# A change to a kernel

A Trainium2 kernel in raw Bass. Each change is traced through the code before it is run; then its result is given, and at the end why.

## The inputs

From the reference program:

~~~python
D_MODEL = 1024
BATCH = 1
SEQ = 256
DEPTH = 2
CHUNK = 64
Q_BLOCK = 128
EPS = 1e-6
N_EVEN = (DEPTH + 1) // 2
N_ODD = DEPTH // 2
A_HEADS = 8
A_NOPE = 64
A_ROPE = 32
A_V = 64
A_Q_LORA = 256
A_KV_LORA = 128
A_THETA = 10000.0
B_HEADS = 8
B_DH = 64
B_LEFT_CHUNKS = 8
B_BAND = B_LEFT_CHUNKS + 1
B_REL_CLIP = 128
EVEN_IN = A_Q_LORA + A_KV_LORA + A_ROPE + 3 * B_HEADS * B_DH
EVEN_MIX = A_HEADS * A_V + B_HEADS * B_DH
C_HEADS = 8
C_DH = 64
C_ROPE = C_DH // 4
ROPE_THETA = 500000.0
C_MIX = C_HEADS * 2 * C_DH
FF_DENSE = 2752
N_EXPERTS = 8
TOP_K = 2
FF_EXPERT = 3584
kernel_name = 'hybrid_mla_band_diffattn_moe_trunk'
_drawn_inputs = setup_inputs
def setup_inputs(seed: int = 0) -> dict:
    key = jax.random.key(seed)
    ks = iter(jax.random.split(key, 40))
    nrm = lambda shape, scale: jax.random.normal(next(ks), shape, jnp.float32) * scale
    gain = lambda shape: 1.0 + nrm(shape, 0.1)
    d = D_MODEL
    x = nrm((BATCH, SEQ, d), 1.0)
    positions = (jax.random.randint(next(ks), (BATCH, 1), 0, 8192, dtype=jnp.int32)
                 + jnp.arange(SEQ, dtype=jnp.int32)[None, :])
    return {
        'x': x,
        'positions': positions,
        'ev_norm_mix': gain((N_EVEN, d)),
        'ev_w_in': nrm((N_EVEN, d, EVEN_IN), d ** -0.5),
        'ev_g_cq': gain((N_EVEN, A_Q_LORA)),
        'ev_g_ckv': gain((N_EVEN, A_KV_LORA)),
        'ev_w_uq': nrm((N_EVEN, A_Q_LORA, A_HEADS, A_NOPE + A_ROPE), A_Q_LORA ** -0.5),
        'ev_w_ukv': nrm((N_EVEN, A_KV_LORA, A_HEADS, A_NOPE + A_V), A_KV_LORA ** -0.5),
        'ev_a_qnorm': gain((N_EVEN, A_NOPE + A_ROPE)),
        'ev_a_knorm': gain((N_EVEN, A_NOPE + A_ROPE)),
        'ev_b_qnorm': gain((N_EVEN, B_DH)),
        'ev_b_knorm': gain((N_EVEN, B_DH)),
        'ev_b_rel_bias': nrm((N_EVEN, B_HEADS, 2 * B_REL_CLIP + 1), 0.5),
        'ev_w_out': nrm((N_EVEN, EVEN_MIX, d), EVEN_MIX ** -0.5),
        'ev_norm_ff': gain((N_EVEN, d)),
        'ev_ff_gate': nrm((N_EVEN, d, FF_DENSE), d ** -0.5),
        'ev_ff_up': nrm((N_EVEN, d, FF_DENSE), d ** -0.5),
        'ev_ff_down': nrm((N_EVEN, FF_DENSE, d), FF_DENSE ** -0.5),
        'od_norm_mix': gain((N_ODD, d)),
        'od_w_qkv': nrm((N_ODD, d, 3 * C_MIX), d ** -0.5),
        'od_c_qnorm': gain((N_ODD, C_DH)),
        'od_c_knorm': gain((N_ODD, C_DH)),
        'od_lam_q1': nrm((N_ODD, C_DH), 0.1),
        'od_lam_k1': nrm((N_ODD, C_DH), 0.1),
        'od_lam_q2': nrm((N_ODD, C_DH), 0.1),
        'od_lam_k2': nrm((N_ODD, C_DH), 0.1),
        'od_c_subnorm': gain((N_ODD, 2 * C_DH)),
        'od_w_out': nrm((N_ODD, C_MIX, d), C_MIX ** -0.5),
        'od_norm_ff': gain((N_ODD, d)),
        'od_router': nrm((N_ODD, d, N_EXPERTS), d ** -0.5),
        'od_ex_gate': nrm((N_ODD, N_EXPERTS, d, FF_EXPERT), d ** -0.5),
        'od_ex_up': nrm((N_ODD, N_EXPERTS, d, FF_EXPERT), d ** -0.5),
        'od_ex_down': nrm((N_ODD, N_EXPERTS, FF_EXPERT, d), FF_EXPERT ** -0.5),
    }
def setup_inputs(seed=0):
    import zlib
    import numpy as np
    out = dict(_drawn_inputs(seed))
    spreads = {}
    factors = {'od_lam_k1': 8.0, 'od_lam_k2': 6.587}
    for name, (base, spread) in spreads.items():
        noise = np.random.default_rng([zlib.crc32(name.encode()), seed]).standard_normal(out[name].shape)
        drawn = base * np.exp(spread * noise) if base else spread * noise
        out[name] = __import__('jax').numpy.asarray(drawn.astype(out[name].dtype))
    for name, factor in factors.items():
        out[name] = (out[name] * factor).astype(out[name].dtype)
    return out
~~~

## The kernel

This version passes the check below. Parts that the changes do not touch are left out, as marked.

~~~python
import math
from contextlib import ExitStack
import numpy as np
import concourse.bass as bass
from concourse import mybir
F32 = mybir.dt.float32
F32R = mybir.dt.float32r
I32 = mybir.dt.int32
ALU = mybir.AluOpType
ACT = mybir.ActivationFunctionType
AX = mybir.AxisListType
P = 128
D = 1024
T = 256
TT = T // P
# ... lines 16 to 21 left out
B_HEADS, B_DH, B_CLIP = 8, 64, 128
EVEN_IN = A_QL + A_KVL + A_ROPE + 3 * B_HEADS * B_DH
# ... lines 24 to 26 left out
O_BK = O_BQ + B_HEADS * B_DH
O_BV = O_BK + B_HEADS * B_DH
# ... lines 29 to 35 left out
RAW = 7
SPLIT = 3
UNIT = 2048
# ... lines 39 to 113 left out
def trunk(nc, w, out):
    with ExitStack() as ctx:
# ... lines 116 to 120 left out
        raw = sb("raw", [P, RAW, UNIT])
        w_hi = sb("w_hi", [P, SPLIT, UNIT], F32R)
        w_lo = sb("w_lo", [P, SPLIT, UNIT], F32R)
        h = sb("h", [P, TT, D])
        xT_hi = sb("xT_hi", [P, DC, T], F32R)
        xT_lo = sb("xT_lo", [P, DC, T], F32R)
        hT_hi = sb("hT_hi", [P, 4, T], F32R)
        hT_lo = sb("hT_lo", [P, 4, T], F32R)
# ... lines 129 to 133 left out
        mask = sb("mask", [P, 384])
# ... lines 135 to 166 left out
        with ExitStack() as dense_stage:
            work = dense_stage.enter_context(nc.sbuf_tensor("work", [P, WORK], F32))
# ... lines 169 to 188 left out
        tail = raw[:, NARROW:RAW, :].rearrange("p a b -> p (a b)")
# ... lines 190 to 193 left out
        bias = carve(work, 9024, B_HEADS, T)
        S0 = 7
        s0 = carve(work, 11072, S0, 384)
        qta, kta = carve(tail, 0, A_HEADS, T), carve(tail, 2048, A_HEADS, T)
        qtb, ktb = carve(tail, 4096, B_HEADS // 2, T), carve(tail, 5120, B_HEADS // 2, T)
        pt0 = carve(work, 7488, 2, 384)
        bias_rev = carve(tail, 0, B_HEADS, T)
        rel = carve(work, 5440, 384)[0:B_HEADS, :]
        sq_c = carve(work, 11072, TT, O_BQ)
        sq_b = carve(work, 11072, TT, 2 * B_HEADS * B_DH)
# ... lines 204 to 206 left out
        hT = carve(xs_flat, 0, DC, T)
# ... lines 208 to 214 left out
        qtc, ktc = carve(work, 6144, C_HEADS, T), carve(work, 8192, C_HEADS, T)
# ... lines 216 to 224 left out
        rel_scratch = nc.dram_tensor("rel_scratch", (B_HEADS, 384), F32, kind="Internal").ap()
# ... lines 226 to 238 left out
        hi_ready = sem("hi_ready")
        lo_ready = sem("lo_ready")
        unit_used = sem("unit_used")
# ... lines 242 to 247 left out
        rel_landed = sem("rel_landed")
        rel_extended = sem("rel_extended")
        rel_stored = sem("rel_stored")
        bias_landed = sem("bias_landed")
# ... lines 252 to 264 left out
        first_hi = sem("first_hi")
        first_lo = sem("first_lo")
# ... lines 267 to 280 left out
        up_vec = sem("up_vec")
# ... lines 282 to 345 left out
        def side(j):
            return slice(j % 2 * P, (j % 2 + 1) * P)
# ... lines 348 to 375 left out
        def _(sp):
# ... lines 377 to 410 left out
            for n in range(DENSE):
                if n == 0:
                    for c, done in enumerate((first_landed, landed[0])):
                        dst = raw[:, 0, c * UNIT // 2:(c + 1) * UNIT // 2].rearrange("p (k n) -> p k n", k=2)
                        sp.dma_start(dst, w_in[:, 2 * c:2 * c + 2, 0:N]).then_inc(done, 16)
                    continue
                if n == 3:
                    other_gains()
                if before(n) is not None:
                    sp.wait_ge(lo_ready, before(n) + 1)
                elif raw_of(n) >= NARROW:
                    sp.wait_ge(pv_done, A_HEADS + B_HEADS)
                for (r, a, m), src in zip(pieces(n), rows(n)):
                    k = src.shape[1]
                    dst = raw[0:r, raw_of(n), a:a + m].rearrange("p (k n) -> p k n", k=k)
                    sp.dma_start(dst, src).then_inc(landed[raw_of(n)], 16)
            def load_expert(i, e):
                for q, (kind, j, u) in enumerate(EXPERT):
                    sp.wait_ge(lo_ready, i * len(EXPERT) + DENSE + q - RAW + 1)
# ... lines 430 to 435 left out
                    dst = raw[:, r, :].rearrange("p (k n) -> p k n", k=2 if kind == "down" else 4)
# ... lines 437 to 450 left out
            for n in range(4):
                nn, t = divmod(n, 2)
                v = slice(nn * N, (nn + 1) * N)
# ... lines 454 to 457 left out
        def _(pool):
# ... lines 459 to 462 left out
            pool.memset(mask[:, :], 0.0).then_inc(pool_chain, 1)
            pool.wait_ge(pool_chain, 3)
            pool.affine_select(out=ident[:, :], in_=ident[:, :], compare_op=ALU.not_equal, fill=1.0,
                               base=0, pattern=[[-1, P]], channel_multiplier=1).then_inc(consts_ready, 1)
            pool.affine_select(out=tri[:, :], in_=tri[:, :], compare_op=ALU.is_gt, fill=0.0,
                               base=0, pattern=[[1, P]], channel_multiplier=-1).then_inc(consts_ready, 1)
            pool.memset(mask[0:CHUNK, CHUNK:P], NEG).then_inc(consts_ready, 1)
            pool.memset(mask[0:CHUNK, 384 - CHUNK:384], NEG).then_inc(consts_ready, 1)
            pool.memset(ones[:, :], 1.0).then_inc(consts_ready, 1)
            for f in range(NF):
                pool.memset(freq[:, f:f + 1], float(FREQ[f])).then_inc(consts_ready, 1)
            pool.iota(slots_i[:, :], pattern=[[1, P]], base=0, channel_multiplier=0).then_inc(consts_ready, 1)
        n_consts = 6 + NF + 1
        @block.scalar
        def _(act):
            chain = [0]
            def link(ins):
                chain[0] += 1
                ins.then_inc(act_chain, 1)
# ... lines 482 to 487 stand in the diff
                for m, name in enumerate(("od_c_qnorm", "od_c_knorm")):
                    act.dma_start(gc_rot[:, m, :], w[name][0, 0:C_ROPE].partition_broadcast(P)).then_inc(rows_landed, 16)
                for m, name in enumerate(("od_lam_q1", "od_lam_k1", "od_lam_q2", "od_lam_k2")):
                    act.dma_start(lamv[:, m, :], w[name][0].partition_broadcast(P)).then_inc(rows_landed, 16)
                act.dma_start(router[:, :, :], w["od_router"][0].rearrange("(k p) e -> p k e", p=P)).then_inc(rows_landed, 16)
            done = [0]
            def split_to(end):
                for n in range(done[0], min(end, DENSE)):
                    if n == 0:
                        act.wait_ge(first_landed, 16)
                        act.activation(w_hi[:, 0, 0:UNIT // 2], raw[:, 0, 0:UNIT // 2], ACT.Copy).then_inc(first_hi, 1)
                        act.wait_ge(landed[0], 16)
                        act.activation(w_hi[:, 0, UNIT // 2:UNIT], raw[:, 0, UNIT // 2:UNIT], ACT.Copy).then_inc(hi_ready, 1)
                        continue
                    act.wait_ge(landed[raw_of(n)], 16 * landings(n))
                    if n >= SPLIT:
                        act.wait_ge(unit_used, n - SPLIT + 1)
                    for r, a, m in pieces(n):
                        ins = act.activation(w_hi[0:r, n % SPLIT, a:a + m], raw[0:r, raw_of(n), a:a + m], ACT.Copy)
                    ins.then_inc(hi_ready, 1)
                done[0] = max(done[0], end)
# ... lines 509 to 524 left out
            def norm_roots(k):
                act.wait_ge(act_chain, chain[0])
                act.activation(root[:, 2 * k:2 * k + TT], ssq[:, 2 * k:2 * k + TT], ACT.Sqrt,
                               scale=1.0 / D, bias=eps[:, 0:1]).then_inc(root_ready, 1)
            def project(kind, layer, u, total, chunks):
                for j in chunks:
                    a, m = cols(j, total)
                    n = AT[kind, j, 1]
                    split_to(n + SPLIT + 1 if kind != "in" else min(n + SPLIT + 1, AT["out0", 0, 0]))
# ... lines 534 to 541 left out
            def exponentials(u, unit, s, slot):
                act.wait_ge(max_ready, unit + 1)
                act.activation(s[:, slot, 0:P], s[:, slot, 0:P], ACT.Exp,
                               bias=negmax[:, u, 0:1], accum_out=psum_l[:, u, 0:1])
                act.activation(s[:, slot, P:384], s[:, slot, P:384], ACT.Exp,
                               bias=negmax[:, u, 1:2], accum_out=psum_l[:, u, 1:2]).then_inc(exp_done, 1)
            def turn_p(head, pt):
                act.wait_ge(p_psum, head + 1)
                if head >= 2:
                    act.wait_ge(pv_done, head - 1)
                act.activation(pt[:, head % 2, :], ps[:, 2 + head % 2, 0:384], ACT.Copy).then_inc(p_turned, 1)
            def turn_y(layer, half):
                for t in range(TT):
                    f = 2 * half + t
                    act.wait_ge(yT_psum, 4 * layer + f + 1)
                    scale = 1.0 if layer == 0 else gcol[:, G_SUB:G_SUB + 1]
                    act.activation(xT_hi[:, 4 * half:4 * half + 4, t * P:(t + 1) * P], blocks(f), ACT.Copy,
                                   scale=scale).then_inc(yT_hi, 1)
            act.wait_ge(consts_ready, 1)
            load_root_table()
            norm_part(0, 0)
            norm_part(0, 1)
            split_to(1)
# ... lines 565 to 571 stand in the diff
            norm_roots(0)
            split_to(SPLIT)
            load_rows()
            act.wait_ge(angles_ready, 1)
            act.activation(trig[:, :, :, :], turns[:, :, :, :], ACT.Sin).then_inc(trig_ready, 1)
            project("in", 0, u0, EVEN_IN, [0])
            act.wait_ge(proj_vec[0], 1)
            act.wait_ge(proj_act[0], 1)
            act.activation(sq_c, u0[:, :, 0:O_BQ], ACT.Square).then_inc(u_squared, 1)
            act.wait_ge(u_sums, 1)
            act.activation(rs[:, 0:2], ss[:, 0:2], ACT.Sqrt, scale=1.0 / A_QL, bias=eps[:, 0:1])
            act.activation(rs[:, 2:4], ss[:, 2:4], ACT.Sqrt, scale=1.0 / A_KVL, bias=eps[:, 0:1])
            act.activation(rs[:, 4:6], ss[:, 4:6], ACT.Sqrt, scale=1.0 / A_ROPE, bias=eps[:, 0:1]).then_inc(u_roots, 1)
            for t in range(TT):
                parts(4 + t, cT(hT_hi, t), 3 * P)
            project("in", 0, u0, EVEN_IN, range(1, UP_AFTER))
            act.wait_ge(unit_used, AT["uq", 0, 0] + 1)
            for t in range(TT):
                for m, (a, n) in enumerate(((0, 512), (512, 256))):
                    act.activation(qa[:, t, a:a + n], ps[:, 2 * t + m, 0:n], ACT.Copy).then_inc(up_act, 1)
            split_to(AT["ukv", 0, 0] + SPLIT + 1)
# ... lines 593 to 597 left out
            split_to(AT["in", UP_AFTER, 0] + SPLIT + 1)
            act.wait_ge(a_sums, 1)
            act.activation(rs[:, 0:32], ss[:, 0:32], ACT.Sqrt, scale=1.0 / A_NOPE, bias=eps[:, 0:1])
            act.activation(rs[:, 32:48], ss[:, 32:48], ACT.Sqrt, scale=1.0 / A_ROPE, bias=eps[:, 0:1]).then_inc(a_roots, 1)
# ... lines 602 to 606 left out
            act.activation(rs[:, 48:80], ss[:, 48:80], ACT.Sqrt, scale=1.0 / B_DH, bias=eps[:, 0:1]).then_inc(u_roots, 1)
# ... lines 608 to 616 left out
            for i in range(A_HEADS + B_HEADS + TURN_LAG):
                if i in (4, 7, 10):
                    split_to(out0 + i // 3)
                if i < A_HEADS + B_HEADS:
# ... lines 621 to 625 left out
            split_to(WIDE_FROM + SPLIT - 1)
# ... lines 627 to 634 left out
            split_to(WIDE_FROM + SPLIT)
            for j in range(FCH + 1):
                for t in range(TT):
                    if j < FCH:
                        split_to(AT["gate", j, t] + SPLIT + 1)
# ... lines 640 to 647 left out
                if j < FCH:
# ... lines 649 to 656 left out
                    split_to(AT["up", j, 1] + SPLIT + 1)
            last_down = AT["qkv", 0, 0] - 1
            split_to(last_down + SPLIT)
# ... lines 660 to 667 left out
            split_to(last_down + SPLIT + 1)
            for m in range(2):
# ... lines 670 to 675 left out
                act.activation(part_groups(rs, m), part_groups(ss, m), ACT.Sqrt, scale=1.0 / C_DH, bias=eps[:, 0:1]).then_inc(u_roots, 1)
# ... lines 677 to 683 left out
            def output_roots(half):
                act.wait_ge(o_sums, half + 1)
                act.activation(half_heads(rs, half), half_heads(ss, half), ACT.Sqrt, scale=1.0 / (2 * C_DH), bias=eps[:, 0:1]).then_inc(o_roots, 1)
            for i in range(C_HEADS + TURN_LAG):
                if i < C_HEADS:
                    for m in range(2):
                        exponentials(2 * i + m, A_HEADS + B_HEADS + 2 * i + m, s1, (2 * i + m) % S1)
# ... lines 691 to 694 left out
                if i >= TURN_LAG:
                    turn_p(A_HEADS + B_HEADS + i - TURN_LAG, pt1)
# ... lines 697 to 701 left out
            split_to(DENSE)
            def split_unit(i, q):
# ... lines 704 to 706 left out
                act.activation(w_hi[:, (DENSE + q) % SPLIT, :], raw[:, r, :], ACT.Copy).then_inc(hi_ready, 1)
            def gathered_hi(p, half):
                act.wait_ge(gather_psum, 4 * p + 2 * half + 1)
                bank = GATHER_BANK[2 * half]
                act.activation(xT_hi[:, 4 * half:4 * half + 4, :], ps[:, bank:bank + 2, :].rearrange("p b (c n) -> p (b c) n", n=T),
                               ACT.Copy).then_inc(x_hi_ready, 1)
            def gathered_lo(p, half):
                act.wait_ge(gather_psum, 4 * p + 2 * half + 2)
                bank = GATHER_BANK[2 * half + 1]
                act.activation(xT_lo[:, 4 * half:4 * half + 4, :], ps[:, bank:bank + 2, :].rearrange("p b (c n) -> p (b c) n", n=T),
# ... lines 717 to 773 left out
            for half in range(2):
                act.wait_ge(gather_psum, half + 1)
                bank = FIRST_BANK[2 * half]
                act.activation(xT_hi[:, 4 * half:4 * half + 4, :], ps[:, bank:bank + 2, :].rearrange("p b (c n) -> p (b c) n", n=T),
# ... lines 778 to 781 left out
            act.activation(xT_lo[:, 4:8, :], ps[:, bank:bank + 2, :].rearrange("p b (c n) -> p (b c) n", n=T), ACT.Copy).then_inc(x_lo_ready, 1)
# ... lines 783 to 796 left out
            outputs(E - 1)
            def spare(n):
                with act.If(n_over > n):
                    turn_selection(PAIRS + n + 1)
                    for half in range(2):
                        act.wait_ge(gather_psum, 4 * (PAIRS + n) + 2 * half + 1)
                        act.activation(xT_hi[:, 4 * half:4 * half + 4, 0:P], blocks(2 * half), ACT.Copy).then_inc(x_hi_ready, 1)
                    for q in range(SPLIT):
                        split_unit(E + n, q)
                    expert(E + n, False, 0, False, False)
                    outputs(E + n)
                    if n + 1 < SPARE:
                        spare(n + 1)
                    act.nop()
            spare(0)
        @block.vector
        def _(dve):
            chain = [0]
            def link(ins):
# ... lines 816 to 832 stand in the diff
                                                w_hi[0:r, n % SPLIT, a:a + m].bitcast(F32), ALU.subtract)
                    ins.then_inc(lo_ready, 1)
                done[0] = max(done[0], end)
            def scale(c, bank, n, first):
                dve.tensor_tensor(scaled[:, c % 2, 0:n * P].rearrange("p (a b) -> p a b", b=P), blocks(bank, n),
                                  gains(first, n, P), ALU.mult).then_inc(scaled_ready, 1)
            def low_part(c, lo, hi, n=4):
                dve.wait_ge(scaled_ready, c + 1)
                dve.wait_ge(parts_hi, c + 1)
                return dve.tensor_tensor(lo, scaled[:, c % 2, 0:n * P].rearrange("p (a b) -> p a b", b=P),
                                         hi.bitcast(F32), ALU.subtract)
            def norm_scale(k, first, c, f):
                t, half = quarter(f)
                dve.wait_ge(xT_psum, 4 * k + f + 1)
                if f >= 2:
                    dve.wait_ge(xT_ready, 4 * k + f - 1)
                scale(c + f, f, 4, first + 4 * half)
            def norm_low(c, f):
                t, half = quarter(f)
                v = (slice(None), slice(4 * half, 4 * half + 4), slice(t * P, (t + 1) * P))
                low_part(c + f, xT_lo[v], xT_hi[v]).then_inc(xT_ready, 1)
            def norm_reciprocals(k):
                dve.wait_ge(root_ready, k + 1)
                dve.reciprocal(rstd[:, 2 * k:2 * k + TT], root[:, 2 * k:2 * k + TT]).then_inc(rstd_ready, 1)
            def add_quarter(stage, f, last):
# ... lines 858 to 862 left out
                v = slice(half * N, (half + 1) * N)
                dve.tensor_tensor(h[:, t, v], h[:, t, v], ps[:, 4 + TT * t + half, :], ALU.add).then_inc(h_ready, 1)
            def add_and_norm(stage, last, k, first, c):
# ... lines 866 to 874 left out
                split_to(last + SPLIT)
                norm_scale(k, first, c, 3)
                norm_low(c, 3)
                norm_reciprocals(k)
# ... lines 879 to 884 left out
            def project(kind, layer, u, total, chunks):
                for j in chunks:
                    n = AT[kind, j, 1]
                    split_to(n + SPLIT + 1 if kind != "in" else min(n + SPLIT + 1, AT["out0", 0, 0]))
# ... lines 889 to 896 left out
            def rotate(x1, x2, cos, sin, tmp):
# ... lines 898 to 901 left out
                dve.tensor_tensor(x1, tmp[0], tmp[1], ALU.subtract)
                link(dve.tensor_tensor(x2, tmp[2], tmp[3], ALU.add))
# ... lines 904 to 906 left out
            def scores(u, unit, s, slot, factor, added, slot_head):
# ... lines 908 to 910 left out
                for a, n, rows in added:
                    ins = dve.scalar_tensor_tensor(out=s[:, slot, a:a + n], in0=ps[:, score_bank(unit), a:a + n], scalar=factor,
                                                   in1=rows, op0=ALU.mult, op1=ALU.add)
                ins.then_inc(scores_read, 1)
                dve.wait_ge(scores_read, unit + 1)
                dve.tensor_reduce(negmax[:, u, 0:1], s[:, slot, 0:P], AX.X, ALU.max, negate=True)
                dve.tensor_reduce(negmax[:, u, 1:2], s[:, slot, P:384], AX.X, ALU.max, negate=True).then_inc(max_ready, 1)
            def low_y(layer, half):
                for t in range(TT):
                    f = 2 * half + t
                    v = (slice(None), slice(4 * half, 4 * half + 4), slice(t * P, (t + 1) * P))
                    dve.wait_ge(yT_hi, 4 * layer + f + 1)
                    if layer == 0:
                        ins = dve.tensor_tensor(xT_lo[v], blocks(f), xT_hi[v].bitcast(F32), ALU.subtract)
                    else:
                        ins = dve.scalar_tensor_tensor(out=xT_lo[v], in0=blocks(f), scalar=gcol[:, G_SUB:G_SUB + 1],
                                                       in1=xT_hi[v].bitcast(F32), op0=ALU.mult, op1=ALU.subtract)
                    ins.then_inc(yT_ready, 1)
            dve.wait_ge(mix_turned, 1)
            dve.tensor_copy(gcol[:, 0:DC], ps[:, 7, 0:DC]).then_inc(mix_ready, 1)
            dve.wait_ge(mix_ready, 1)
# ... lines 932 to 948 stand in the diff
            link(dve.tensor_copy(pos_f[:, :], pos_i[:, :]))
            for t in range(TT):
                ins = dve.tensor_scalar(angle[:, t, :], freq[:, :], pos_f[:, t:t + 1], None, ALU.mult)
            link(ins)
            dve.tensor_scalar(turns[:, 0, :, :], angle[:, :, :], 1.0 / (2 * math.pi), None, ALU.mult)
            link(dve.tensor_scalar(turns[:, 1, :, :], angle[:, :, :], 1.0 / (2 * math.pi), 0.25, ALU.mult, ALU.add))
            link(dve.tensor_scalar(turns[:, :, :, :], turns[:, :, :, :], ROUND, None, ALU.add))
            link(dve.tensor_scalar(turns[:, :, :, :], turns[:, :, :, :], ROUND, None, ALU.subtract))
            for m in range(2):
                ins = dve.scalar_tensor_tensor(out=trig[:, m, :, :], in0=turns[:, m, :, :], scalar=-TURN_1,
                                               in1=angle[:, :, :], op0=ALU.mult, op1=ALU.add)
            link(ins)
            for part in (TURN_2, TURN_3):
                link(dve.scalar_tensor_tensor(out=trig[:, :, :, :], in0=turns[:, :, :, :], scalar=-part,
                                              in1=trig[:, :, :, :], op0=ALU.mult, op1=ALU.add))
            link(dve.tensor_scalar(trig[:, 1, :, :], trig[:, 1, :, :], math.pi / 2, None, ALU.add))
            dve.tensor_scalar(turns[:, :, :, :], trig[:, :, :, :], PI_BELOW, -PI_BELOW, ALU.min, ALU.max).then_inc(angles_ready, 1)
            st = bias_rev.ap[0][0]
            def reversed_keys(head, first, n):
                last = bias_rev[:, head, T - 1 - first:T - first]
                return bass.AP(last.tensor, last.offset, [[st, P], [-1, n]])
            split_to(SPLIT)
            dve.wait_ge(rows_landed, 16 * n_rows)
            for m in range(2):
                ins = dve.tensor_tensor(lamv[:, 2 * m, :], lamv[:, 2 * m, :], lamv[:, 2 * m + 1, :], ALU.mult)
            link(ins)
            for m in range(2):
                ins = dve.tensor_reduce(lams[:, m:m + 1], lamv[:, 2 * m, :], AX.X, ALU.add)
            ins.then_inc(lam_sums, 1)
# ... lines 978 to 986 stand in the diff
            dve.tensor_reduce(ss[:, 2:4], sq_c[:, :, O_CKV:O_KR], AX.X, ALU.add)
            dve.tensor_reduce(ss[:, 4:6], sq_c[:, :, O_KR:O_BQ], AX.X, ALU.add).then_inc(u_sums, 1)
            dve.wait_ge(u_roots, 1)
            link(dve.reciprocal(rs[:, 0:6], rs[:, 0:6]))
            for t in range(TT):
                dve.tensor_scalar(u0[:, t, 0:O_CKV], u0[:, t, 0:O_CKV], rs[:, t:t + 1], None, ALU.mult)
                dve.tensor_scalar(u0[:, t, O_CKV:O_KR], u0[:, t, O_CKV:O_KR], rs[:, 2 + t:3 + t], None, ALU.mult).then_inc(c_normed, 1)
            for t in range(TT):
                dve.scalar_tensor_tensor(out=kr[:, t, :], in0=u0[:, t, O_KR:O_BQ], scalar=rs[:, 4 + t:5 + t],
                                         in1=ga_rot[:, 1, :], op0=ALU.mult, op1=ALU.mult)
            for t in range(TT):
                dve.wait_ge(c_psum, t + 1)
                scale(4 + t, t, 3, G_C)
            for t in range(TT):
                low_part(4 + t, cT(hT_lo, t), cT(hT_hi, t), 3).then_inc(c_ready, 1)
            project("in", 0, u0, EVEN_IN, range(1, UP_AFTER))
            dve.wait_ge(unit_used, AT["ukv", 0, 0] + 1)
            for t in range(TT):
# ... lines 1005 to 1010 stand in the diff
            dve.tensor_reduce(ss[:, 32:48], sqa[:, :, A_NOPE:A_QK], AX.X, ALU.add).then_inc(a_sums, 1)
            split_to(AT["in", UP_AFTER, 0] + SPLIT + 1)
            dve.wait_ge(a_roots, 1)
            link(dve.reciprocal(rs[:, 0:48], rs[:, 0:48]))
            qh = qa.rearrange("p t (g d) -> p (t g) d", d=A_QK)
            kh = ka.rearrange("p t (g d) -> p t g d", d=A_QK)
            kvh = kva.rearrange("p t (g d) -> p t g d", d=A_NOPE + A_V)
            dve.tensor_tensor(qh[:, :, 0:A_NOPE], qh[:, :, 0:A_NOPE], rs[:, 0:16].unsqueeze(2).to_broadcast([P, 16, A_NOPE]), ALU.mult)
            for t in range(TT):
                dve.tensor_tensor(kh[:, t, :, 0:A_NOPE], kvh[:, t, :, 0:A_NOPE],
                                  rs[:, 16 + 8 * t:24 + 8 * t].unsqueeze(2).to_broadcast([P, 8, A_NOPE]), ALU.mult)
            link(dve.tensor_tensor(qh[:, :, A_NOPE:A_QK], qh[:, :, A_NOPE:A_QK],
                                   rs[:, 32:48].unsqueeze(2).to_broadcast([P, 16, A_ROPE]), ALU.mult))
            link(dve.tensor_tensor(qh[:, :, A_NOPE:A_QK], qh[:, :, A_NOPE:A_QK],
                                   ga_rot[:, 0:1, :].to_broadcast([P, 16, A_ROPE]), ALU.mult))
            project("in", 0, u0, EVEN_IN, [UP_AFTER])
            dve.wait_ge(trig_ready, 1)
            q4 = qa.rearrange("p t (g d) -> p t g d", d=A_QK)
# ... lines 1029 to 1038 left out
            dve.tensor_reduce(ss[:, 48:80].rearrange("p (t g) -> p t g", t=TT),
                              sq_b.rearrange("p t (g d) -> p t g d", d=B_DH), AX.X, ALU.add).then_inc(u_sums, 1)
# ... lines 1041 to 1064 left out
            for u in range(A_HEADS + B_HEADS):
                if u in (6, 9, 12):
                    split_to(out0 + u // 3 - 1)
                if u < A_HEADS:
                    added, factor = [(0, 384, mask[:, :])], A_QK ** -0.5
                else:
                    row = bias[:, u - A_HEADS, :]
                    added, factor = [(0, P, row[:, P:T]), (P, T, row)], B_DH ** -0.5
# ... lines 1073 to 1079 left out
            split_to(WIDE_FROM + 1)
            add_and_norm(0, AT["out0", 0, DC // 2 - 1], 1, G_FF0, 6)
            split_to(WIDE_FROM + SPLIT)
            for j in range(FCH + 1):
                for t in range(TT):
                    if j < FCH:
                        split_to(AT["gate", j, t] + SPLIT + 1)
                    if j >= 1:
# ... lines 1088 to 1091 left out
                        if m % P:
                            v = (slice(0, m % P), whole, slice(t * P, (t + 1) * P))
                            dve.tensor_tensor(hT_lo[v], ps[0:m % P, bank, whole * P:(whole + 1) * P], hT_hi[v].bitcast(F32), ALU.subtract)
                        v = (slice(None), slice(0, whole), slice(t * P, (t + 1) * P))
                        dve.tensor_tensor(hT_lo[v], blocks(bank, whole), hT_hi[v].bitcast(F32), ALU.subtract).then_inc(ff_hT, 1)
                if j < FCH:
                    m = cols(j, FF)[1]
                    split_to(AT["up", j, 0] + SPLIT + 1)
# ... lines 1100 to 1104 left out
                    split_to(AT["up", j, 1] + SPLIT + 1)
            last_down = AT["qkv", 0, 0] - 1
            split_to(last_down + SPLIT - 1)
            add_and_norm(1, last_down, 2, G_MIX1, 10)
            split_to(last_down + SPLIT + 1)
            dve.wait_ge(lam_exps, 1)
            link(dve.tensor_tensor(lams[:, 4:5], lams[:, 3:4], lams[:, 2:3], ALU.subtract))
            link(dve.tensor_scalar(lams[:, 5:6], lams[:, 4:5], -LAM_INIT, None, ALU.add))
            cos, sin = tables(NF_A, NF_C, C_GROUPS)
            for m in range(2):
# ... lines 1115 to 1117 left out
                dve.tensor_reduce(part_groups(ss, m), sqc[:, :, m * C_MIX:(m + 1) * C_MIX].rearrange("p t (g d) -> p t g d", d=C_DH),
                                  AX.X, ALU.add).then_inc(u_sums, 1)
# ... lines 1120 to 1136 left out
            def difference(i):
# ... lines 1138 to 1142 left out
                for t, (c0, c1) in enumerate(((0, P), (P, 384))):
                    ins = dve.scalar_tensor_tensor(out=s1[:, a, c0:c1], in0=s1[:, b, c0:c1], scalar=coef[:, i, t:t + 1],
                                                   in1=s1[:, a, c0:c1], op0=ALU.mult, op1=ALU.add)
                ins.then_inc(diff_done, 1)
            for i in range(C_HEADS + DIFF_LAG):
                if i < C_HEADS:
                    for m in range(2):
                        scores(2 * i + m, 16 + 2 * i + m, s1, (2 * i + m) % S1, C_DH ** -0.5, [(0, 384, mask[:, :])],
                               16 + i - S1 // 2 if i >= S1 // 2 else None)
                if i >= C_HEADS - 1:
                    split_to(AT["out1", 0, 0] + i - C_HEADS + 2)
# ... lines 1154 to 1157 left out
            def output_norm(half):
# ... lines 1159 to 1161 left out
                dve.tensor_reduce(half_heads(ss, half), squares, AX.X, ALU.add).then_inc(o_sums, 1)
# ... lines 1163 to 1172 left out
            split_to(DENSE)
            def split_unit(i, q):
                dve.wait_ge(hi_ready, i * len(EXPERT) + DENSE + q + 1)
                k = (DENSE + q) % SPLIT
                dve.tensor_tensor(w_lo[:, k, :], raw[:, raw_of(DENSE + q), :], w_hi[:, k, :].bitcast(F32),
                                  ALU.subtract).then_inc(lo_ready, 1)
# ... lines 1179 to 1185 left out
            norm_reciprocals(3)
            dve.wait_ge(hg_ready, TT)
            dve.wait_ge(rstd_ready, 4)
            def low_tokens(t):
                dve.wait_ge(xg_hi_ready, t + 1)
                dve.scalar_tensor_tensor(out=xg_lo[:, t, :], in0=hg[:, t, :], scalar=rstd[:, 6 + t:7 + t], in1=xg_hi[:, t, :].bitcast(F32),
                                         op0=ALU.mult, op1=ALU.subtract).then_inc(xg_lo_ready, 1)
# ... lines 1193 to 1197 left out
            link(dve.tensor_scalar(load8[:, 8, :], slots_f[:, 0:E], -1.0, float(E), ALU.mult, ALU.add))
# ... lines 1199 to 1210 left out
            link(dve.scalar_tensor_tensor(out=g[:, 3, :, :], in0=g[:, 2, :, :], scalar=-3e38, in1=g[:, 0, :, :],
                                          op0=ALU.mult, op1=ALU.add))
            top(g[:, 3, :, :], 2, 4, 5)
            dve.tensor_tensor(g[:, 6, :, :], g[:, 2, :, :], g[:, 5, :, :], ALU.add).then_inc(chosen_ready, 1)
            dve.tensor_tensor(gs[:, 4, :], gs[:, 2, :], gs[:, 0, :], ALU.subtract).then_inc(gate_diff, 1)
            dve.wait_ge(chosen_ready, 1)
            link(dve.tensor_scalar(g[:, 9, :, :], g[:, 6, :, :], -FAR, FAR, ALU.mult, ALU.add))
            dve.wait_ge(rank_psum, 1)
            link(dve.tensor_tensor(rank[:, :, 0:E], g[:, 9, :, :], ps[:, 6, 0:TT * E].rearrange("p (t e) -> p t e", e=E), ALU.add))
            def gates():
                dve.wait_ge(gate_exp, 1)
                link(dve.tensor_scalar(gs[:, 6, :], gs[:, 5, :], 1.0, None, ALU.add))
# ... lines 1223 to 1226 left out
                link(dve.tensor_tensor(comb[:, :, 0:E], g[:, 7, :, :], g[:, 8, :, :], ALU.add))
            def spare_counts():
# ... lines 1229 to 1232 left out
                link(dve.tensor_tensor(load8[:, 2, 1:E], load8[:, 1, 1:E], load8[:, 1, 0:E - 1], ALU.add))
                dve.tensor_copy(load8[:, 5, 0:2], load8[:, 2, 0:2])
                link(dve.tensor_tensor(load8[:, 5, 2:E], load8[:, 2, 2:E], load8[:, 2, 0:E - 2], ALU.add))
            def spare_picks():
                dve.tensor_copy(load8[:, 1, 0:4], load8[:, 5, 0:4])
                link(dve.tensor_tensor(load8[:, 1, 4:E], load8[:, 5, 4:E], load8[:, 5, 0:E - 4], ALU.add))
                dve.tensor_tensor(over_s[:, SPARE:SPARE + 1], load8[:, 1, E - 1:E], load8[:, 0, E - 1:E], ALU.add)
# ... lines 1240 to 1243 left out
            def spare_item(s):
                pick = load8[:, 2 + s:3 + s, :].to_broadcast([P, TT, E])
                dve.tensor_reduce(over_s[:, 4 + s:5 + s], load8[:, 2 + s, :], AX.X, ALU.add)
# ... lines 1247 to 1249 left out
                dve.tensor_reduce(over_s[:, s:s + 1], load8[:, 5 + s, :], AX.X, ALU.add)
                dve.tensor_scalar(over_s[:, 8 + s:9 + s], over_s[:, 4 + s:5 + s], -FAR, FAR - P, ALU.mult, ALU.add)
                dve.tensor_reduce(gs[:, 9 + s, :], g[:, 10 + s, :, :], AX.X, ALU.add)
                link(dve.tensor_reduce(comb[:, :, E + s], g[:, 13 + s, :, :], AX.X, ALU.add))
                link(dve.tensor_scalar(rank[:, :, E + s], gs[:, 9 + s, :], over_s[:, 8 + s:9 + s], None, ALU.add))
# ... lines 1255 to 1260 left out
            def gathered_lo(p, half):
                dve.wait_ge(gather_psum, 4 * p + 2 * half + 2)
                bank = GATHER_BANK[2 * half + 1]
                dve.tensor_copy(xT_lo[:, 4 * half:4 * half + 4, :],
                                ps[:, bank:bank + 2, :].rearrange("p b (c n) -> p (b c) n", n=T)).then_inc(x_lo_ready, 1)
            def outputs(i):
                for nn in range(2):
                    dve.wait_ge(y_hi_ready, 2 * i + nn + 1)
                    v = slice(nn * N, (nn + 1) * N)
                    dve.tensor_tensor(y_lo[:, v], ps[:, 6 + nn, :], y_hi[:, v].bitcast(F32), ALU.subtract).then_inc(y_lo_ready, 1)
            def add_scattered(i, n):
                nn, t = divmod(n, 2)
                v = slice(nn * N, (nn + 1) * N)
                dve.wait_ge(scatter_psum, 4 * i + n + 1)
                dve.scalar_tensor_tensor(out=h[:, t, v], in0=ps[:, 2 + n, :], scalar=comb[:, t, bass.ds(i, 1)], in1=h[:, t, v],
                                         op0=ALU.mult, op1=ALU.add).then_inc(scatter_read, 1)
            def hidden_turned(i, m):
                dve.wait_ge(hT_part, i * ECH + m + 1)
                dve.tensor_tensor(hT_lo[:, :, side(m)], blocks(4 + m % 2), hT_hi[:, :, side(m)].bitcast(F32),
                                  ALU.subtract).then_inc(hT_ready, 1)
# ... lines 1281 to 1329 left out
            dve.tensor_copy(xT_lo[:, 0:4, :], ps[:, bank:bank + 2, :].rearrange("p b (c n) -> p (b c) n", n=T)).then_inc(x_lo_ready, 1)
# ... lines 1331 to 1362 left out
        def _(pe):
            def split(n):
                pe.wait_ge(lo_ready, n + 1)
                k = {"uq": 2, "ukv": 1, "out0": 2, "out1": 2, "down": 2}.get(STREAM[n][0], 4)
                m = pieces(n)[0][2] if len(pieces(n)) == 1 else 2 * D
                return [x[:, n % SPLIT, 0:m].rearrange("p (k n) -> p k n", k=k) for x in (w_hi, w_lo)]
# ... lines 1369 to 1382 left out
            def last_unit(stage, k, rows, x_hi, x_lo, hi, lo, stop):
                for f in range(4):
                    t, half = quarter(f)
                    tok, col = slice(t * P, (t + 1) * P), slice(half * N, (half + 1) * N)
# ... lines 1387 to 1394 left out
            def first_unit():
                for c in range(4):
                    if c == 0:
                        pe.wait_ge(first_lo, 1)
                    if c == 2:
                        pe.wait_ge(lo_ready, 1)
                    for t in range(TT):
                        if c == 0:
                            pe.wait_ge(xT_ready, t + 1)
                        tok, col = slice(t * P, (t + 1) * P), slice(c * N, (c + 1) * N)
                        ins = product(ps[:, 4 + t, :], xT_hi[:, c, tok], xT_lo[:, c, tok], w_hi[:, 0, col], w_lo[:, 0, col], c == 0, False)
                ins.then_inc(unit_used, 1)
            def project(layer, kind, total, k, chunks):
                for j in chunks:
                    m = cols(j, total)[1]
                    for u in range(2):
                        if layer == 0 and j == 0 and u == 0:
                            first_unit()
                            continue
                        hi, lo = split(AT[kind, j, u])
                        for t in range(TT):
# ... lines 1416 to 1421 left out
                            tok = slice(t * P, (t + 1) * P)
# ... lines 1423 to 1441 left out
            def scores(unit, q, k):
# ... lines 1443 to 1446 left out
                pe.matmul(ps[:, b, P:384], q(1), k(T), start=True, stop=True).then_inc(scores_psum, 1)
            def turn_p(head, ready, count, s, slot):
                pe.wait_ge(ready, count)
                if head >= 2:
                    pe.wait_ge(p_turned, head - 1)
                for n in range(3):
                    ins = pe.transpose(ps[:, 2 + head % 2, n * P:(n + 1) * P], s[:, slot, n * P:(n + 1) * P], ident[:, :])
                ins.then_inc(p_psum, 1)
            def weigh_values(layer, n, pt, v, width):
                head = 16 * layer + n
                bank, at = output_bank(layer, n)
                per = 2 if layer else 4
                pe.wait_ge(p_turned, head + 1)
                if n % per == 0 and n >= 2 * per:
                    pe.wait_ge(outputs_ready, 4 * layer + n // per - 1)
                p = pt[:, head % 2, :]
# ... lines 1463 to 1466 left out
            def out_projection(layer):
# ... lines 1468 to 1479 left out
                for u in range(DC // 2):
# ... lines 1481 to 1487 left out
                    for c in range(2):
                        k = 2 * u + c
                        for n in range(4):
                            t, nn = divmod(n, 2)
                            tok, col = slice(t * P, (t + 1) * P), slice(nn * N, (nn + 1) * N)
# ... lines 1493 to 1535 left out
            heads = A_HEADS + B_HEADS
            for i in range(heads + VALUE_LAG):
                if i < A_HEADS:
                    scores(i, lambda t: qta[0:A_QK, i, t * P:(t + 1) * P], lambda n: kta[0:A_QK, i, 0:n])
                elif i < heads:
                    pair, m = divmod(i - A_HEADS, 2)
                    r = slice(m * B_DH, (m + 1) * B_DH)
# ... lines 1543 to 1561 left out
            for j in range(FCH + 1):
                for part, kind in enumerate(("gate", "up")):
                    for u in range(2):
                        if j < FCH:
                            m = cols(j, FF)[1]
                            hi, lo = split(AT[kind, j, u])
                            for t in range(TT):
# ... lines 1569 to 1574 left out
                                tok = slice(t * P, (t + 1) * P)
# ... lines 1576 to 1584 left out
                if j >= 1:
# ... lines 1586 to 1590 left out
                    for k in range(4 * (j - 1), min(4 * j, FK)):
# ... lines 1592 to 1594 left out
                        for n in range(4):
                            t, nn = divmod(n, 2)
                            tok, col = slice(t * P, (t + 1) * P), slice(nn * N, (nn + 1) * N)
# ... lines 1598 to 1614 left out
            for i in range(C_HEADS + VALUE_LAG):
                if i < C_HEADS:
                    for m in range(2):
                        r = slice(m * C_DH, (m + 1) * C_DH)
# ... lines 1619 to 1639 left out
            def gather(r, bank, width):
                part, half = (xg_hi, xg_lo)[r % 2], r // 2
                each = N // width
                for c in range(4):
                    at = slice(c % each * width, (c % each + 1) * width)
# ... lines 1645 to 1648 left out
            def scatter(i, count, odd):
                pe.wait_ge(selT_ready, count)
                for n in range(4):
# ... lines 1652 to 1654 left out
                    tok, col = slice(t * P, (t + 1) * P), slice(nn * N, (nn + 1) * N)
# ... lines 1656 to 1662 left out
            def expert(i, even, p, begun, gathers, tok):
# ... lines 1664 to 1675 left out
                for q, (kind, j, u) in enumerate(EXPERT):
# ... lines 1677 to 1681 left out
                    pe.wait_ge(lo_ready, first + q + 1)
                    k = (DENSE + q) % SPLIT
                    hi, lo = w_hi[:, k, :], w_lo[:, k, :]
                    if kind == "down":
                        last = j == ECH - 1 and u == 1
                        for c, nn in ([(0, 0), (1, 0), (0, 1), (1, 1)] if last else [(0, 0), (0, 1), (1, 0), (1, 1)]):
                            col = slice(c * D + nn * N, c * D + (nn + 1) * N)
# ... lines 1689 to 1692 left out
                    else:
# ... lines 1694 to 1698 left out
                        for c in range(4):
                            col = slice(c * N, (c + 1) * N)
# ... lines 1701 to 1711 left out
                    if gathers:
                        if q == LAST_UP:
                            pe.wait_ge(sel_ready, p + 2)
                            gather(0, GATHER_BANK[0], T)
                        if q == LAST_UP + 1:
                            gather(1, GATHER_BANK[1], T)
                        if q == LAST_UP + 2:
                            pe.wait_ge(x_hi_ready, 2 * p + 3)
                            gather(2, GATHER_BANK[2], T)
                            pe.wait_ge(x_lo_ready, 2 * p + 3)
                            gather(3, GATHER_BANK[3], T)
            def pair(p, begun, gathers):
                expert(p * 2, True, p, begun, False, slice(0, P))
                expert(p * 2 + 1, False, p, True, gathers, slice(P, 2 * P))
            pe.wait_ge(sel_ready, 1)
            pe.wait_ge(xg_hi_ready, TT)
            gather(0, FIRST_BANK[0], T)
            gather(2, FIRST_BANK[2], T)
            pe.wait_ge(xg_lo_ready, TT)
            gather(1, FIRST_BANK[1], T)
            pe.wait_ge(x_hi_ready, 1)
            gather(3, FIRST_BANK[3], T)
# ... lines 1734 to 1740 left out
            def spare(n):
                with pe.If(n_over > n):
# ... lines 1743 to 1750 left out
                    expert(E + n, False, 0, False, False, slice(0, P))
# ... lines 1752 to 1757 left out
        def _(pool):
            pool.wait_ge(rel_extended, 1)
            pool.dma_start(rel_scratch, rel[:, :]).then_inc(rel_stored, 16)
            pool.wait_ge(rel_stored, 16)
            for head in range(B_HEADS):
                shifted = bass.AP(rel_scratch.tensor, head * 384 + 1, [[1, P], [1, T]])
                pool.dma_start(bias_rev[:, head, :], shifted).then_inc(bias_landed, 16)
            pool.wait_ge(unit_used, AT["out1", 0, 0] + 1)
            pool.dma_start(gain_ff[:, :], w["od_norm_ff"][0].partition_broadcast(P)).then_inc(gain_ff_landed, 16)
_INS = ['x', 'positions', 'ev_norm_mix', 'ev_w_in', 'ev_g_cq', 'ev_g_ckv', 'ev_w_uq', 'ev_w_ukv',
        'ev_a_qnorm', 'ev_a_knorm', 'ev_b_qnorm', 'ev_b_knorm', 'ev_b_rel_bias', 'ev_w_out',
# ... lines 1769 to 1772 left out
def kernel(**inputs):
# ... lines 1774 to 1783 left out
    out = nc.dram_tensor("out_0_dram", (1, T, D), _mybir.dt.float32, kind="ExternalOutput").ap()
# ... lines 1785 to 1787 left out
~~~

## The check

Each version is built for the chip and then run in the instruction-level simulator with its race detector on. The run must end, and the outputs must be finite and agree with the reference within bounds. A version can fail by a data race, a semaphore race, a deadlock, NaN or inf, wrong values, a read of memory that it has not written, or a refusal by the build. The simulator fills memory that was never written with NaN and refuses most reads of bytes that still belong to an earlier tile.

## Change 1, to the kernel above

~~~diff
--- before.py
+++ after.py
@@ -482,6 +482,7 @@
                 act.wait_ge(act_chain, chain[0])
             act.wait_ge(gain_ones, 1)
             act.dma_start(gain_rows[G_MIX0:G_MIX0 + DC, :], w["ev_norm_mix"][0].rearrange("(k p) -> k p", p=P)).then_inc(mix_landed, 16)
+            act.dma_start(rel[:, 0:2 * B_CLIP + 1], w["ev_b_rel_bias"][0]).then_inc(rel_landed, 16)
             def load_rows():
                 for m, name in enumerate(("ev_a_qnorm", "ev_a_knorm")):
                     act.dma_start(ga_rot[:, m, :], w[name][0, A_NOPE:A_QK].partition_broadcast(P)).then_inc(rows_landed, 16)
@@ -565,7 +566,6 @@
             norm_part(0, 2)
             norm_part(0, 3)
             act.dma_start(pos_i[:, :], w["positions"][0].rearrange("(t p) -> p t", p=P)).then_inc(pos_landed, 16)
-            act.dma_start(rel[:, 0:2 * B_CLIP + 1], w["ev_b_rel_bias"][0]).then_inc(rel_landed, 16)
             split_to(2)
             for t in range(TT):
                 norm_square(0, t)
@@ -816,17 +816,13 @@
                 chain[0] += 1
                 ins.then_inc(vec_chain, 1)
                 dve.wait_ge(vec_chain, chain[0])
-            done = [0]
+            def first_low(half, hi_done, lo_done):
+                v = slice(half * UNIT // 2, (half + 1) * UNIT // 2)
+                dve.wait_ge(hi_done, 1)
+                dve.tensor_tensor(w_lo[:, 0, v], raw[:, 0, v], w_hi[:, 0, v].bitcast(F32), ALU.subtract).then_inc(lo_done, 1)
+            done = [1]
             def split_to(end):
                 for n in range(done[0], min(end, DENSE)):
-                    if n == 0:
-                        dve.wait_ge(first_hi, 1)
-                        dve.tensor_tensor(w_lo[:, 0, 0:UNIT // 2], raw[:, 0, 0:UNIT // 2], w_hi[:, 0, 0:UNIT // 2].bitcast(F32),
-                                          ALU.subtract).then_inc(first_lo, 1)
-                        dve.wait_ge(hi_ready, 1)
-                        dve.tensor_tensor(w_lo[:, 0, UNIT // 2:UNIT], raw[:, 0, UNIT // 2:UNIT], w_hi[:, 0, UNIT // 2:UNIT].bitcast(F32),
-                                          ALU.subtract).then_inc(lo_ready, 1)
-                        continue
                     dve.wait_ge(hi_ready, n + 1)
                     for r, a, m in pieces(n):
                         ins = dve.tensor_tensor(w_lo[0:r, n % SPLIT, a:a + m], raw[0:r, raw_of(n), a:a + m],
@@ -932,17 +928,18 @@
             norm_scale(0, G_MIX0, 0, 0)
             norm_scale(0, G_MIX0, 0, 1)
             norm_low(0, 0)
-            split_to(1)
+            first_low(0, first_hi, first_lo)
             norm_low(0, 1)
+            first_low(1, hi_ready, lo_ready)
             norm_scale(0, G_MIX0, 0, 2)
             norm_scale(0, G_MIX0, 0, 3)
             norm_low(0, 2)
             norm_low(0, 3)
-            split_to(2)
-            norm_reciprocals(0)
             dve.wait_ge(rel_landed, 16)
             dve.tensor_copy(rel[:, 2 * B_CLIP + 1:384],
                             rel[:, 2 * B_CLIP:2 * B_CLIP + 1].to_broadcast([B_HEADS, 383 - 2 * B_CLIP])).then_inc(rel_extended, 1)
+            split_to(2)
+            norm_reciprocals(0)
             dve.wait_ge(pos_landed, 16)
             dve.wait_ge(consts_ready, n_consts)
             dve.tensor_copy(slots_f[:, :], slots_i[:, :])
@@ -978,9 +975,6 @@
             turn_gains()
             dve.wait_ge(gains_ready, 2)
             dve.tensor_tensor(router_g[:, :, :], router[:, :, :], gains(G_FF1, DC, E), ALU.mult).then_inc(router_ready, 1)
-            dve.wait_ge(bias_landed, 16 * B_HEADS)
-            for head in range(B_HEADS):
-                dve.tensor_tensor(bias[:, head, :], reversed_keys(head, 0, T), mask[:, P:384], ALU.add)
             project("in", 0, u0, EVEN_IN, [0])
             dve.wait_ge(u_squared, 1)
             dve.tensor_reduce(ss[:, 0:2], sq_c[:, :, 0:O_CKV], AX.X, ALU.add)
@@ -1005,6 +999,9 @@
                 for m in range(2):
                     dve.tensor_copy(kva[:, t, m * N:(m + 1) * N], ps[:, 4 + 2 * t + m, :]).then_inc(up_vec, 1)
             split_to(AT["ukv", 0, 0] + SPLIT + 1)
+            dve.wait_ge(bias_landed, 16 * B_HEADS)
+            for head in range(B_HEADS):
+                dve.tensor_tensor(bias[:, head, :], reversed_keys(head, 0, T), mask[:, P:384], ALU.add)
             dve.wait_ge(a_squared, 1)
             dve.tensor_reduce(ss[:, 0:16], sqa[:, :, 0:A_NOPE], AX.X, ALU.add)
             dve.tensor_reduce(ss[:, 16:32].rearrange("p (t g) -> p t g", t=TT), sqk, AX.X, ALU.add)
~~~

### Trace

1. Hunks in order.
   - ACT: the `rel` load (`rel_landed` +16) moves up to just behind the `gain_rows` load.
   - ACT: the old issue after `pos_i` goes.
   - DVE: the `n == 0` arm of `split_to` becomes `first_low(half, hi_done, lo_done)`, and `done = [1]`. It touches `w_lo[:,0]`, `raw[:,0]`, `w_hi[:,0]`, `first_hi`, `hi_ready`, `first_lo` and `lo_ready`.
   - DVE: `first_low(0)` stands before `norm_low(0, 1)` and `first_low(1)` after it. The `rel` extension moves ahead of `split_to(2)` and `norm_reciprocals(0)`.
   - DVE: the `bias_landed` wait and the eight `bias` adds leave the place before `project("in", 0, u0, EVEN_IN, [0])`.
   - DVE: the same block lands after the `kva` copies and `split_to(AT["ukv", 0, 0] + SPLIT + 1)`.

2. `first_low` by number. `v` is 0:1024 for half 0 and 1024:2048 for half 1, the same columns as the removed code. Half 0 waits `first_hi` >= 1, raised after the ACT copy of columns 0:1024. Half 1 waits `hi_ready` >= 1, raised after the copy of 1024:2048. Each increments its semaphore by one, so `lo_ready` reaches 1 for unit 0, then 2 for unit 1. `done = [1]` makes `split_to(2)` run only n = 1. No unit is skipped or counted twice.

3. Can the interleaving with `norm_low(0, 1)` close a cycle? That call needs `parts_hi` for quarter 1. ACT runs `norm_part(0, 0)`, `norm_part(0, 1)`, then `split_to(1)`. Quarter 1 comes before the second half of the split on ACT, so DVE's new order agrees with ACT's. PE's `first_unit` waits `first_lo`, then `xT_ready` 1 and 2, then `lo_ready` 1. DVE produces `first_lo`, `xT_ready` 2 and `lo_ready` 1 without a printed wait on that product. No cycle shows.

4. The `rel` load. Its bytes are `carve(work, 5440, 384)[0:B_HEADS, :]`, columns 0:257. It has one increment of 16, and DVE waits 16 before reading column 256 and writing 257:384. The extension copies 127 columns: 383 - 256 = 127 and 384 - 257 = 127. Issue is earlier on ACT, so the wait ahead of `split_to(2)` is met without DVE producing anything more. No printed earlier line writes `work` at 5440.

5. The chain behind `rel`. Pool waits `rel_extended` 1 and issues `pool.dma_start(rel_scratch, rel[:, :]).then_inc(rel_stored, 16)`, then waits 16 and issues eight loads into `bias_rev`, each +16 on `bias_landed`, 128 in all. DVE's wait is `16 * B_HEADS` = 128, so the full count covers the store too. That wait was therefore also the only printed one telling DVE that the store had finished reading `rel`. Which DVE writes now precede it?

6. Passed over by the move are `project` chunk 0, the sums, the `rs` reciprocal, the `u0` scaling, `kr`, the two `scale` writes, the low parts, `project` chunks 1 to `UP_AFTER` - 1, `split_to(AT["ukv", 0, 0] + SPLIT + 1)`, and the `kva` copies: `dve.tensor_copy(kva[:, t, m * N:(m + 1) * N], ...)`. The copies cover 2 × 1024 = 2048 columns. Does any sit on columns 5440:5824?

7. The carve lines of `u0`, `qa`, `ka` and `kva` are left out, so their offsets must come from sizes. EVEN_IN = 256 + 128 + 32 + 1536 = 1952, so `u0` takes 3904 columns. `qa` takes 2 × 768 = 1536, ending at 5440 when packed. `ka` also takes 1536 and `kva` 2048. Packed, 5440 + 1536 + 2048 = 9024, exactly the base of `bias`. The open question is which of the two begins at 5440.

8. `pt0 = carve(work, 7488, 2, 384)` settles that as far as printed lines can. 5440 + 2048 = 7488, the end of a `kva` placed first and the start of `ka`. With `ka` first, `kva` would be 6976:9024, and `pt0` at 7488:8256 would overwrite the values of layer 0 while attention weighs them, unless they were copied elsewhere. With `kva` first, `pt0` covers `ka`, whose rows have already been turned into `kta`. So `kva` is 5440:7488 and `rel` is its first 384 columns on partitions 0-7.

9. Order on those bytes: t = 0, m = 0 writes 5440:5952, over all of `rel`. Its waits are `unit_used` >= `AT["ukv", 0, 0] + 1`, raised by PE, and the queue before it. PE depends on `lo_ready`, `xT_ready`, `c_ready` and the like; none printed derives from `rel_stored` or `bias_landed`. DVE raised `rel_extended` itself, which orders only the start of the store. The DMA page of the Trainium skill says data movement is known finished only from the full completion count, and no printed line brings that to DVE before the copy. The DMA read of `rel` and the DVE write of `kva` are unordered.

10. In practice the store may finish long before `ukv`. That is timing, not a semaphore edge; a race detector judges the edge. In the old order, wait 128 stood before the copies and supplied it.

11. Remaining reach of the moved block. `bias` at 9024:11072 does not meet `sq_c` from 11072. `bias_rev` is tail 0:2048 and `qta` shares it. `qta` needs normalised `qa`, which DVE makes after the moved adds, so that reuse stays ordered. The `raw` loads with `raw_of(n) >= NARROW` wait on `pv_done` or on earlier users. `sqa` and `sqk` are written by ACT, and their carve is left out; no verdict rests on them. `ka` is written after the wait, so a `ka` at 5440 would have been safe.

12. Weighing. Hunks 1 to 4 keep their counts and order. The lost `bias_landed` wait ahead of the `kva` copies leaves the `rel` store's read unordered against the copy over the same columns, on every schedule. The reservation is that `kva`'s base is inferred from 5440, 7488 and 9024. The forecast is a reported data race on `work` between pool's `rel_scratch` store and the first `kva` copy.

Verdict before the run: it fails with a data race (chance of passing: 17 in 100).

### Result

The version failed with a data race.

~~~text
RaceCondition: Single-core race (core 0)
WRITE(work) without proper synchronization with prior op READ(work) that updates rel_stored to 16, but this WRITE only waited on rel_stored >= 0. The prior op is SDMA packets on SWDGE queue 0 (qPoolDynamic) engines 0,1,2,3,4,5,6,7 (#0 on engine 0).
Prior Instruction I-14503 :  PL DMACopy wait:S[rel_extended]>=1 out=[dt.float32@rel_scratch_set:[[384, 8], [1, 384]]] in=[dt.float32@work_set+5440:[[13760, 8], [1, 384]]] queue=qPoolDynamic mode=Copy oob_is_err=True cce_op=AluOpType.bypass single_packet=False ant_dge_precooked=False  update:S[rel_stored]+=16
Current Instruction I-3776 : DVE TensorCopy wait:S[unit_used]>=6 out=[dt.float32@work_set+5440:[[13760, 128], [1, 512]]] in=[dt.float32@ps_set+2048:[[4096, 128], [1, 512]]]  update:S[up_vec]++1
  F
~~~

## Trying a fix

Step 9 found this. I-14503 is pool's `rel_scratch` store reading `work` from 5440 on 8 rows; I-3776 is the first `kva` copy, 512 columns from 5440, waiting only `unit_used` >= 6. DVE needs `rel_stored` 16 before it; the moved `bias_landed` wait can stay.

~~~diff
--- before.py
+++ after.py
@@ -995,4 +995,5 @@
                 low_part(4 + t, cT(hT_lo, t), cT(hT_hi, t), 3).then_inc(c_ready, 1)
             project("in", 0, u0, EVEN_IN, range(1, UP_AFTER))
+            dve.wait_ge(rel_stored, 16)
             dve.wait_ge(unit_used, AT["ukv", 0, 0] + 1)
             for t in range(TT):
~~~

The store's full 16 now precedes every `kva` copy, so its read of `rel` has ended. Nothing else increments `rel_stored`, and DVE raised `rel_extended` long before, so no cycle arises. What remains is a hidden second fault: the adds now read `bias_rev` later, and the carves of `sqa` and `sqk`, written by ACT, are left out. If either lies in tail 0:2048, a race would follow. Chance of passing: 80 in 100.

The patched version passed the check.

The pass confirms that the full count of `rel_stored` before the `kva` copies closes the race; the patched version was not run on a chip. It cures the fault with no more order than needed. Only the overlap of those copies with the store is given up; the moved adds stay. The forecast's risk about `sqa` and `sqk` guessed at left-out carves, and no race on them appeared.

## Why change 1 failed

The rule: an engine may overwrite a DMA's source only behind that DMA's full completion count, or behind something ordered after it. The message reports a breach of it: the copy waited on `rel_stored >= 0` where the store raises it to 16. The Trainium skill's DMA page likewise takes only the full completion count as the end of a DMA. Before the change the `bias_landed` wait supplied this indirectly, because Pool waits for the store before it issues the eight loads. On a chip nothing holds the copy back either; harm is possible but likely rare, and was not run.

The trace in hindsight. The forecast was right, and step 9 decided it. Steps 7 and 8 inferred the base of `kva`, whose carve is left out; the message settles it. Step 9's "5440:5952" matches the printed 512 columns. Steps 4 and 5 hold in their counts, 127 columns and 16 × 8 = 128. Step 12's "Hunks 1 to 4 keep their counts and order" holds for the counts and for the order that the semaphores need, though these hunks do move the load of `rel`, its extension and the halves of `first_low`; the patched version keeps them and passes. Step 11 left `sqa` and `sqk` open, and that pass reports no race on them in the moved block's new place.

To carry over. When a wait on a DMA chain is moved later on an engine, list every access by that engine that it now follows. Check each write against the bytes that any DMA in the chain reads or writes, and each read against the bytes that any of them writes; where they meet, another edge must order the two.
